# A change to a kernel

A Trainium2 kernel in raw Bass. Each change is traced through the code before it is run; then its result is given, and at the end why.

## The inputs

From the reference program:

~~~python
D_MODEL = 1024
BATCH = 1
SEQ = 128
DEPTH = 2
DEC_BATCH = 1
DEC_SEQ = 512
PAST_LEN = 128
GRID_W = 64
HEAD_DIM = 64
MLA_HEADS = 8
MLA_Q_LORA = 256
MLA_KV_LORA = 128
MLA_NOPE = 64
MLA_ROPE = 32
MLA_V = 64
SWA_HEADS = 4
SWA_KV_HEADS = 2
SWA_GROUP = SWA_HEADS // SWA_KV_HEADS
SWA_WINDOW = 128
SWA_BLOCK = 128
NA_HEADS = 4
NA_KH_MAX = 8
NA_KW = 16
N_GROUPS = 4
EXPERTS_PER_GROUP = 4
N_EXPERTS = N_GROUPS * EXPERTS_PER_GROUP
EXPERT_FF = 256
TOP_K = 2
N_MOD = 6
Q_BLOCK = 128
ROPE_THETA = 10000.0
EPS = 1e-6
MASK_VALUE = -1e30
MLA_SCALE = (MLA_NOPE + MLA_ROPE) ** -0.5
HEAD_SCALE = HEAD_DIM ** -0.5
MIX_WIDTH = MLA_HEADS * MLA_V + SWA_HEADS * HEAD_DIM + NA_HEADS * HEAD_DIM
IN_SWA = (SWA_HEADS + 2 * SWA_KV_HEADS) * HEAD_DIM
IN_NA = 3 * NA_HEADS * HEAD_DIM
D_IN = MLA_Q_LORA + MLA_KV_LORA + MLA_ROPE + IN_SWA + IN_NA
kernel_name = 'hybrid_dit_mla_swa_na_hmoe_step'
~~~

The reference program's inputs, by name, type and shape:

~~~text
x_prompt: float32 [1, 128, 1024]
x_sample: float32 [1, 512, 1024]
cache_mla_ckv: float32 [1, 2, 128, 128]
cache_mla_kpe: float32 [1, 2, 128, 32]
cache_swa_k: float32 [1, 2, 128, 2, 64]
cache_swa_v: float32 [1, 2, 128, 2, 64]
cache_na_k: float32 [1, 2, 128, 4, 64]
cache_na_v: float32 [1, 2, 128, 4, 64]
c: float32 [1, 1024]
c_ctx: float32 [1024]
w_mod: float32 [2, 1024, 6144]
b_mod: float32 [2, 6144]
norm1: float32 [2, 1024]
norm2: float32 [2, 1024]
w_in: float32 [2, 1024, 1696]
g_qa: float32 [2, 256]
w_uq: float32 [2, 256, 768]
g_kva: float32 [2, 128]
w_ukv: float32 [2, 128, 1024]
swa_sink: float32 [2, 4]
na_rpb: float32 [2, 4, 15, 31]
w_out: float32 [2, 1024, 1024]
w_router_grp: float32 [2, 1024, 4]
w_router_exp: float32 [2, 1024, 16]
w_gate: float32 [2, 16, 1024, 256]
w_up: float32 [2, 16, 1024, 256]
w_down: float32 [2, 16, 256, 1024]
norm_final: float32 [1024]
~~~

## The kernel

This version passes the check below. Parts that the changes do not touch are left out, as marked.

~~~python
from contextlib import ExitStack
import numpy as np
import concourse.bass as bass
from concourse import mybir
F32 = mybir.dt.float32
BF16 = mybir.dt.bfloat16
I32 = mybir.dt.int32
U32 = mybir.dt.uint32
ALU = mybir.AluOpType
ACT = mybir.ActivationFunctionType
AX = mybir.AxisListType
P = 128
D = 1024
KD = D // P
# ... lines 15 to 17 left out
TILES = 5
KVT = 6
TOK = TILES * P
# ... lines 21 to 23 left out
NE = 16
FF = 256
MLA_H, NOPE, ROPE, MV = 8, 64, 32, 64
QK = NOPE + ROPE
# ... lines 28 to 31 left out
RW = 24
MLA_SCALE = float(QK) ** -0.5
# ... lines 34 to 37 left out
LAST = TILES - 1
# ... lines 39 to 46 left out
LATE_LIST = [[(i, e) for i, n in enumerate(late) for e in range(2 - n, 2)] for late in LATE]
LATE_BANK = [[0, 2], [0, 4, 6, 2, 0]]
WHOLE = [[], [2, 4]]
# ... lines 50 to 55 stand in the diff
RPB_ROW = 64
def h2_no(L, i):
    return TILES * L + i + 1
# ... lines 59 to 62 left out
    for L in range(DEPTH):
# ... lines 64 to 72 left out
class Lane:
    def __init__(self, full, free):
        self.full, self.free = full, free
        self.number, self.freed, self.jobs, self.frees = {}, {}, 0, 0
    def take(self, pe, key, frees=1):
        if self.frees:
            pe.wait_ge(self.free, self.frees)
        self.jobs += 1
        self.frees += frees
        self.number[key] = self.jobs
        self.freed[key] = self.frees
    def __getitem__(self, key):
        return self.number[key]
def program(nc, t_in, t_out):
    with ExitStack() as ctx:
# ... lines 88 to 94 left out
        ring = sb("ring", [P, 4 * 8 * 512])
# ... lines 96 to 99 left out
        heads = big[:, 0:5120].rearrange("p (t n) -> p t n", t=TILES)
        hoT = big[:, 1024:6144].rearrange("p (t k n) -> p t k n", t=TILES, k=KD)
        mrow = sb("mrow", [P, 3, 512])
        wuq = sb("wuq", [P, 2, 768])
        wukv = sb("wukv", [P, 1024])
        wr = sb("wr", [P, KD, RW])
# ... lines 106 to 109 left out
        modc2 = sb("modc2", [P, 2, 2, KD])
        bwr = sb("bwr", [P, 2, RW])
# ... lines 112 to 115 left out
        cst, at = {}, 0
# ... lines 117 to 131 left out
        def place(at, *dims):
            n = int(np.prod(dims))
            assert at + n <= ARENA, (at, dims)
            a = arena[:, at:at + n]
            if len(dims) == 2:
                a = a.rearrange("p (a b) -> p a b", a=dims[0])
            return a, at + n
        cqT, o = place(0, 2, TOK)
# ... lines 140 to 156 left out
        y2, o = place(o, 2, D)
        junk7, o = place(o, 512)
        slot0 = [arena[:, i * 4096:(i + 1) * 4096].rearrange("p (k n) -> p k n", k=8) for i in range(4)]
        y1f, o = place(0, TILES, D)
        assert o <= A1
        y2f, o = place(A1 + 2 * D, TILES, D)
        assert o <= 4 * 4096 + 4 * D
# ... lines 164 to 166 left out
        pt2a, o = place(o, 3, 640)
        pt2 = [[big[:, 0:640], pt2a[:, 0]], [pt2a[:, 1], pt2a[:, 2]]]
        assert o <= BIAS
# ... lines 170 to 180 stand in the diff
        r_sum, o = place(o, TILES, NE)
        r_me, o = place(o, NE)
        r_pp, o = place(o, NE)
        r_oh, o = place(o, 2, NE)
        r_gi, o = place(o, 8)
        r_ei, o = place(o, 8)
        r_ix, o = place(o, 4)
# ... lines 188 to 199 stand in the diff
        dn2, o = place(WEIGHTS, 2048)
        exp3, o = place(o, 6144)
        xg, o = place(0, 2, D)
        xgT, o = place(o, 2, D)
# ... lines 204 to 206 left out
        yb, o = place(o, 2, D)
        P6_END = o
        rowG = arena[:, A1 - D:A1]
        oh, _ = place(A1 + 2 * D, TOK)
        gu_at = [ring[:, 0:4096], ring[:, 6144:10240], ring[:, 12288:16384], exp3[:, 0:4096]]
        dn_at = [ring[:, 4096:6144], ring[:, 10240:12288], dn2, exp3[:, 4096:6144]]
# ... lines 213 to 249 left out
        ps = ctx.enter_context(nc.psum_tensor("ps", [P, 8, 512], F32))
        def two(b, n=1024):
            return ps[:, b:b + 2, :].rearrange("p a b -> p (a b)")[:, 0:n]
        S = [Lane(sem(f"s{i}_full"), sem(f"s{i}_free")) for i in range(2)]
        T = Lane(sem("t_full"), sem("t_free"))
        O = Lane(sem("o_full"), sem("o_free"))
        M = Lane(sem("m_full"), sem("m_free"))
# ... lines 257 to 264 left out
        xh_in = sem("xh_in")
# ... lines 266 to 271 left out
        mods_out, rows_in, g1_in = sem("mods_out"), sem("rows_in"), sem("g1_in")
# ... lines 273 to 275 left out
        nmax_done, q_done = sem("nmax_done"), sem("q_done")
# ... lines 277 to 289 left out
        ov = [{n: sem(f"ov{L}_{n}") for n in ("x", "w", "xT", "xTe", "h", "sg", "hid", "hT", "hTe", "d", "y", "out", "zero", "full", "soon", "same")}
# ... lines 291 to 309 left out
        def then(eng, who, ins):
            steps[who] += 1
            ins.then_inc(step[who], 1)
            eng.wait_ge(step[who], steps[who])
# ... lines 314 to 380 left out
        def _(pe):
            def transpose(out, in_):
                return pe.transpose(out, in_, ident)
            def spin(b, n):
                for _ in range(n):
                    pe.matmul(ps[:, b, 0:256], zeros[:, 0:P], zeros[:, :], start=True, stop=True)
# ... lines 387 to 402 left out
            def mod_columns(L):
                M.take(pe, ("mc", L))
                pe.wait_ge(mods_done, 3 * L + 1)
                for c in range(4):
                    mm = transpose(ps[:, 7, c * P:(c + 1) * P], mrow[:, 0, c * P:(c + 1) * P])
                mm.then_inc(M.full, 1)
            def mod_columns2(L, g):
                M.take(pe, ("mc2", L, g))
                pe.wait_ge(mods_done, 3 * L + g + 1)
                for c in range(4):
                    mm = transpose(ps[:, 7, c * P:(c + 1) * P], mrow[:, g, c * P:(c + 1) * P])
                mm.then_inc(M.full, 1)
# ... lines 415 to 425 stand in the diff
                def scores(p, halves):
                    pr = pairs[p]
                    for h in halves:
                        S[h].take(pe, ("s", L, phase, p))
                    for n, (at, lo, hi) in enumerate(pr["k"]):
                        for h in halves:
                            mm = pe.matmul(two(2 * h)[:, at:at + hi - lo], queries(pr, h), keys(pr, h, lo, hi),
                                           start=(at % 512 == 0), stop=True, skip_group_check=True)
                            if n == len(pr["k"]) - 1:
                                mm.then_inc(S[h].full, 1)
# ... lines 436 to 444 left out
                def values(p):
                    pr = pairs[p]
                    O.take(pe, ("o", L, phase, p))
                    pe.wait_ge(T.free, T.freed[("p", L, phase, p, 1)])
# ... lines 449 to 454 left out
                for s in range(STEPS[phase]):
# ... lines 456 to 458 left out
                    if phase == 2:
                        if turning:
                            turn(s - 3, 0)
                        if s == 3:
                            spin(7, 3)
                        if s < len(pairs):
                            scores(s, (0, 1))
                        if s < 2:
                            spin(7, 4)
                        if turning:
                            turn(s - 3, 1)
                        if s == len(pairs) + 1:
                            for h in range(2):
                                pe.wait_ge(S[h].free, S[h].freed[("s", L, 2, len(pairs) - 1)])
                        if s > len(pairs):
                            spin(3, 1)
                    else:
# ... lines 476 to 483 stand in the diff
                        values(s - 4)
                    if phase == 2:
                        for g, at in enumerate(MOD_AT):
# ... lines 487 to 489 left out
                        for g in (1, 2):
                            if s == MOD_AT[g - 1] + 3:
                                mod_columns2(L, g)
# ... lines 493 to 500 stand in the diff
                pe.wait_ge(pick_done, TILES * L + i + 1)
                pe.matmul(ps[:, 6, 0:NE], upper, r_T, start=True, stop=False, skip_group_check=True)
                pe.matmul(ps[:, 6, 0:NE], ones, r_sum[:, i - 1, :] if i else cst["first"],
                          start=False, stop=True, skip_group_check=True).then_inc(O.full, 1)
            def ranks(L, s):
                for i in range(TILES):
                    if s - PROJ[i] == ROUTE[i] and i < LAST:
                        O.take(pe, ("rt", L, i))
                        pe.wait_ge(M.free, M.freed[("h2", L, i, 1)])
                        for k in range(KD):
                            mm = pe.matmul(ps[:, 6, 0:RW], h2T[:, k * P:(k + 1) * P], wr[:, k, :],
                                           start=(k == 0), stop=(k == KD - 1))
                        mm.then_inc(O.full, 1)
                    if s - PROJ[i] == POS[i]:
                        rank(L, i)
                        if i == LAST:
# ... lines 517 to 521 left out
                            for n, j in ((0, i), (1, 0)):
                                mm = pe.matmul(ps[:, 7, n * NE:(n + 1) * NE], ones, r_sum[:, j, :], start=(n == 0), stop=True,
                                               skip_group_check=True)
                            mm.then_inc(M.full, 1)
            def first_rows(L, i, half):
                if i == 0:
                    pe.wait_ge(S[half].free, S[half].freed[("s", L, 4, len(PAIRS[4]) - 1)])
                pe.wait_ge(oh_done, TILES * L + i + 1)
                pe.wait_ge(h_done, h2_no(L, i))
                for k in range(4):
                    at = (4 * half + k) * P
                    mm = pe.matmul(ps[:, 1 + 2 * half, k * P:(k + 1) * P], h2_rows(i)[:, at:at + P],
                                   oh[:, i * P:(i + 1) * P], start=(i == 0 and k == 0), stop=(i == LAST),
                                   skip_group_check=True)
                if i == LAST:
                    mm.then_inc((half_xT, e_xT)[half], 1)
            def beside(L, s):
                for i in range(TILES):
                    t, n = ORDER[i], s - PROJ[i]
                    if n == ROUTE[i] - 1 and i == LAST:
                        T.take(pe, ("rt", L, i))
                        pe.wait_ge(S[1].free, S[1].freed[("h2", L, i, 0)])
# ... lines 544 to 556 left out
                    if n in (OUT, OUT + 1):
# ... lines 558 to 562 left out
                        last = 4 * i + 3
                        assert PAIRS[4][last]["t"] == t
                        pe.wait_ge(O.free, O.freed[("o", L, 4, last)])
# ... lines 566 to 573 left out
                    if n == ROUTE[i] and i == LAST:
                        first_rows(L, 1, 0)
                        pe.wait_ge(M.free, M.freed[("h2", L, i, 1)])
# ... lines 577 to 600 left out
            for L in range(DEPTH):
# ... lines 602 to 610 left out
                def turn_proj(i):
# ... lines 612 to 621 left out
                    pe.wait_ge(S[1].free, S[1].freed[("in", L, i)])
# ... lines 623 to 629 left out
                for s in range(TILES + 1):
                    if s < TILES:
                        pe.wait_ge(T.free, T.freed[("h", L, s)])
                        for half in range(2):
# ... lines 634 to 642 left out
                            mm.then_inc(S[half].full, 1)
# ... lines 644 to 655 left out
                def uq(i):
                    t = ORDER[i]
                    T.take(pe, ("uq", L, i))
                    for n, w in ((0, 512), (512, 256)):
                        for k in range(2):
                            mm = pe.matmul(ps[:, 4 + n // 512, 0:w], cqT[:, k, t * P:(t + 1) * P], wuq[:, k, n:n + w],
                                           start=(k == 0), stop=(k == 1))
                    mm.then_inc(T.full, 1)
                def qturn(i):
                    S[i % 2].take(pe, ("qt", L, i))
                    pe.wait_ge(q_done, TILES * L + i + 1)
                    for h in range(MLA_H):
                        b = 2 * (i % 2) + h // 4
# ... lines 669 to 675 stand in the diff
                        for n, w in ((0, 512), (512, 256)):
                            mm = pe.matmul(ps[:, 2 * (i % 2) + n // 512, 0:w], wukv[:, i * P:(i + 1) * P],
                                           ckvT[:, n:n + w], start=True, stop=True)
                        mm.then_inc(S[i % 2].full, 1)
                    lane, b = ((O, 6), (M, 7))[i % 2]
# ... lines 681 to 687 stand in the diff
                meet(pe, "pe")
                attention(L, 4)
                E0 = NE * L
# ... lines 691 to 779 left out
                pe.wait_ge(M.free, M.freed[("late", L, L)])
# ... lines 781 to 823 left out
        def _(sp):
# ... lines 825 to 830 left out
            def small_loads(L):
                sp.dma_start(wuq[:, :, :], t_in["w_uq"][L].rearrange("(k p) n -> p k n", p=P)).then_inc(small_in, 16)
                sp.dma_start(wukv[:, :], t_in["w_ukv"][L]).then_inc(small_in, 16)
                sp.dma_start(wr[:, :, :], t_in["w_r"][L].rearrange("(k p) n -> p k n", p=P)).then_inc(small_in, 16)
# ... lines 835 to 838 left out
            def x_load(src, i):
                t = ORDER[i]
                sp.dma_start(x7[:, i, :], src[t * P:(t + 1) * P, :]).then_inc(x7_in[i], 16)
# ... lines 842 to 859 left out
            for L in range(DEPTH):
                w_out = t_in["w_out"][L].rearrange("(k p) n -> p k n", p=P)
                sp.wait_ge(post_done, TILES * L + 1)
                sp.wait_ge(S[1].free, S[1].freed[("in", L, 0)])
# ... lines 864 to 869 left out
                for half in range(2):
                    sp.wait_ge(S[half].full, S[half][("in", L, TILES - 1)])
# ... lines 872 to 884 left out
                for kind in range(2):
                    sp.dma_start(mods[kind, 2 * D:6 * D].rearrange("(g i n) -> i g n", g=2, i=4),
                                 mrow[kind:kind + 97:32, 1:3, :]).then_inc(mods_out, 16)
# ... lines 888 to 903 left out
                pass_by("sp")
                sp.wait_ge(mods_out, 32 * (L + 1))
                meet(sp, "sp")
# ... lines 907 to 913 stand in the diff
                    for half in range(2):
# ... lines 915 to 926 stand in the diff
                            for kind in (1, 0):
                                row_load(rowG2[:, kind, :], 5, kind, g2_in)
                    if i == LAST:
# ... lines 930 to 932 left out
                        sp.wait_ge(S[0].full, S[0][("out", L, i, 1)])
                        half_up_load(2, 2, 0)
                    sp.wait_ge(res_done, 2 * (TILES * L + i + 1))
                    sp.dma_start(xbuf[t * P:(t + 1) * P, :], heads[:, i, :]).then_inc(xs_out, 16)
                sp.wait_ge(hA_done, norm_no(L, 2, LAST))
# ... lines 938 to 1004 left out
        def _(act):
            def attention(L, phase):
                pairs = PAIRS[phase]
                base = PPL * L + PBASE[phase]
                def exps(p, h):
# ... lines 1010 to 1020 left out
                    else:
                        act.activation(buf[:, 0:w], two(2 * h, w), ACT.Exp, bias=stat["nm"][:, col], scale=1.0,
                                       accum_out=stat["sm"][:, col]).then_inc(S[h].free, 1)
                def copy(p, h):
# ... lines 1025 to 1029 left out
                    act.activation(pt[phase][p % 2][h][:, 0:a * P], two(4, a * P), ACT.Copy).then_inc(T.free, 1)
                def outputs(p):
                    pr = pairs[p]
                    act.wait_ge(O.full, O[("o", L, phase, p)])
                    act.activation(hoT[:, AT[pr["t"]], pr["chunk"], :], ps[:, 6, 0:P], ACT.Copy).then_inc(O.free, 1)
                for s in range(STEPS[phase]):
# ... lines 1036 to 1042 left out
                                exps(s, h)
                    else:
                        for h in range(2):
                            if turning:
# ... lines 1047 to 1056 stand in the diff
                    if n in (OUT + 2, OUT + 3):
                        half = n - OUT - 2
                        at = 18 * half + i
                        act.wait_ge(res_done, 2 * (TILES * L + i) + half + 1)
                        then(act, "act", act.activation(junk4.bitcast(BF16)[:, 0:512],
                                                        heads[:, i, half * 512:(half + 1) * 512], ACT.Square, scale=D ** -0.5,
# ... lines 1063 to 1065 left out
                    if n == TURN0[i]:
                        kind = int(ORDER[i] == 4)
# ... lines 1068 to 1072 left out
                        for k in range(4):
                            cp = act.activation(h2T[:, k * P:(k + 1) * P], ps[:, b, k * P:(k + 1) * P], ACT.Copy,
                                                scale=modc2[:, kind, 1, k:k + 1])
# ... lines 1076 to 1080 left out
            act.activation(sc[:, :, 0:1], cc[:, 0, :].unsqueeze(2), ACT.Silu).then_inc(sc_set, 1)
            act.activation(sc[:, :, 1:2], cc[:, 1, :].unsqueeze(2), ACT.Silu).then_inc(sc_set, 1)
            j7 = junk7.bitcast(BF16)
            def square(L, i):
# ... lines 1085 to 1090 left out
                act.activation(j7, x7[:, i, :], ACT.Square, scale=D ** -0.5, accum_out=ssq[:, i:i + 1]).then_inc(sq_done, 1)
# ... lines 1092 to 1109 left out
            for L in range(DEPTH):
# ... lines 1111 to 1113 left out
                for s in range(TILES + 1):
# ... lines 1115 to 1117 left out
                    if s < TILES:
# ... lines 1119 to 1122 left out
                        act.wait_ge(S[0].free, S[0].freed[("in", L, i)])
# ... lines 1124 to 1131 left out
                        act.wait_ge(S[1].full, S[1][("in", L, i)])
# ... lines 1133 to 1137 left out
                        act.activation(v_loc[:, kv, :], ps[:, 3, 0:384], ACT.Copy).then_inc(S[1].free, 1)
                    if s >= 1:
                        for i in ([5, 0] if s == 1 else [s - 1]):
# ... lines 1141 to 1143 left out
                            if i < 5:
                                t0 = ORDER[i] * P
                                act.activation(cqT[:, :, t0:t0 + P], ps[:, 4, 0:256].rearrange("p (k n) -> p k n", k=2), ACT.Copy)
                                act.activation(ckvT[:, k0:k0 + P], ps[:, 4, 256:384], ACT.Copy)
                            else:
                                act.activation(ckvT[:, k0:k0 + P], ps[:, 4, 0:P], ACT.Copy)
                            act.activation(kpeT[0:ROPE, k0:k0 + P], ps[0:ROPE, 4, 384:512], ACT.Copy).then_inc(T.free, 1)
                            act.wait_ge(O.full, O[("xn", L, i)])
                            kn = ps[:, 6, 256:512] if i < 5 else ps[:, 6, 0:256]
                            if i < 5:
                                act.activation(qn[:, :, t0:t0 + P], ps[:, 6, 0:256].rearrange("p (k n) -> p k n", k=2),
                                               ACT.Copy, scale=HEAD_SCALE)
                            act.activation(knT[:, :, k0:k0 + P], kn.rearrange("p (k n) -> p k n", k=2),
                                           ACT.Copy).then_inc(O.free, 1)
                if L > 0:
                    act.wait_ge(x7_out[TILES - 1], 16 * L)
# ... lines 1160 to 1170 stand in the diff
                        act.activation(kT[0:64, 2 * i, :], two(2, 768)[0:64], ACT.Copy)
                        act.activation(kT[0:64, 2 * i + 1, :], two(2, 768)[64:128], ACT.Copy).then_inc(S[1].free, 1)
# ... lines 1173 to 1179 stand in the diff
                                       ACT.Copy).then_inc(S[0].free, 1)
                meet(act, "act")
                attention(L, 4)
# ... lines 1183 to 1187 left out
                def x_copy(e, b, early):
# ... lines 1189 to 1191 left out
                    act.activation(xgT[:, b, 0:512], ps[:, 4, :], ACT.Copy).then_inc(e_xTa, 1)
# ... lines 1193 to 1196 left out
                act.activation(xgT[:, 0, 0:512], ps[:, 1, :], ACT.Copy).then_inc(e_xTa, 1)
# ... lines 1198 to 1211 left out
                with act.If(n_ov > 0):
                    with act.Fori(0, NOVF) as c:
# ... lines 1214 to 1216 left out
                        act.activation(xgT[:, 0, 512:1024], ps[:, 5, :], ACT.Copy).then_inc(ov[L]["xTe"], 1)
                        act.wait_ge(ov[L]["h"], n)
                        act.activation(sg[:, 0, :], ps[:, 0, 0:FF], ACT.Silu).then_inc(ov[L]["sg"], 1)
                if L == DEPTH - 1:
                    for i in range(TILES):
                        if i in WHOLE[L]:
                            act.wait_ge(late_full, 4 * L + 2 * i + 2)
                            src = two(LATE_BANK[L][i])
                        else:
                            act.wait_ge(comb_done, TILES * L + (0, 1, None, 2)[i] + 1)
                            src = x7[:, i, :]
# ... lines 1228 to 1232 left out
        def _(pool):
# ... lines 1234 to 1261 left out
            pool.memset(mrow[:, :, :], 0.0).then_inc(half_set, 1)
# ... lines 1263 to 1266 left out
            def bias_loads(L, g):
                bm = t_in["b_mod"][L].rearrange("(g i n) -> i g n", g=3, i=4)
                for i in range(4):
                    pool.dma_start(mrow[32 * i:32 * i + 2, g:g + 1, :],
                                   bm[i:i + 1, g:g + 1].broadcast_to([2, 1, 512])).then_inc(bmod_in, 16)
            def vector_loads(L):
                pool.dma_start(gqa[:, :], t_in["g_qa"][L:L + 1, :].broadcast_to([P, 256])).then_inc(vec_in, 16)
# ... lines 1274 to 1277 left out
            for L in range(DEPTH):
# ... lines 1279 to 1352 left out
                if L == DEPTH - 1:
                    pool.dma_start(nrm[:, :], t_in["norm_final"].unsqueeze(0).broadcast_to([P, D])).then_inc(nrm_in, 16)
# ... lines 1355 to 1405 left out
        def _(dve):
            TT, TS, STT = dve.tensor_tensor, dve.tensor_scalar, dve.scalar_tensor_tensor
            def mod_rows(L, g):
                dve.wait_ge(M.full, M[("mod", L, g)])
                dve.wait_ge(bmod_in, 192 if L == 0 else 192 * L + (64 if g == 0 else 192))
                TT(mrow[:, g, :], ps[:, 7, :], mrow[:, g, :], ALU.add).then_inc(mods_done, 1)
                dve.wait_ge(mods_done, 3 * L + g + 1)
                dve.sem_inc(M.free, 1)
            def mod_columns(L):
# ... lines 1415 to 1417 left out
                for r in range(2):
                    last = dve.tensor_copy(modc[:, r].rearrange("p v (a c) -> p c (v a)", a=2), columns[:, :, :, r])
# ... lines 1420 to 1423 left out
            def mod_columns2(L, g):
# ... lines 1425 to 1427 left out
                for r in range(2):
                    last = dve.tensor_copy(modc2[:, r, g - 1, :].rearrange("p (a c) -> p c a", a=2), columns[:, :, a:a + 2, r])
                then(dve, "dve", last)
                dve.sem_inc(M.free, 1)
                if g == 1:
                    dve.sem_inc(mc2_done, 1)
                else:
                    STT(modc2[:, :, 1, :], modc2[:, :, 1, :], 1.0, n2c[:, L:L + 1, :].broadcast_to([P, 2, KD]), ALU.add,
# ... lines 1436 to 1444 stand in the diff
            def add_soon(L, i, j, cols=slice(0, D)):
                if j == 0 and cols.start == 0:
                    dve.wait_ge(x7_in[i], 16 * (L + 2))
                    dve.wait_ge(y_in[i], 32 * (L + 1))
                return STT(x7[:, i, cols], soon_y[L][i][j][:, cols], soon_w[:, ORDER[i], j:j + 1], x7[:, i, cols],
                           ALU.mult, ALU.add)
            def add_late(L, i):
                for n in range(2):
                    cols = slice(n * 512, (n + 1) * 512)
                    dve.wait_ge(late_full, 4 * L + 2 * i + n + 1)
                    last = TT(x7[:, i, cols], x7[:, i, cols], ps[:, LATE_BANK[L][i] + n, :], ALU.add)
                last.then_inc(comb_done, 1)
# ... lines 1457 to 1476 left out
            def add_x(L, i, b):
                dve.wait_ge(x7_in[i], 16 * (L + 2))
                STT(x7[:, i, :], b, wts[:, ORDER[i], 0:1], x7[:, i, :], ALU.mult, ALU.add).then_inc(comb_done, 1)
# ... lines 1480 to 1497 left out
            def rope(x, cos, sin, tmp, heads, dim):
# ... lines 1499 to 1507 left out
                for j in range(2):
                    o = halves(tmp[:, 1, 0:n], j).rearrange("p (h a) d -> p h a d", a=2)
                    i = halves(x, 1 - j).rearrange("p (h a) d -> p h a d", a=2)
                    last = TT(o, i, table(sin, j), ALU.mult)
                then(dve, "dve", last)
                return TT(x, tmp[:, 0, 0:n], tmp[:, 1, 0:n], ALU.add)
            def attention(L, phase):
                pairs = PAIRS[phase]
                base = PPL * L + PBASE[phase]
                def maximum(p, h):
                    pr, w, col = pairs[p], pairs[p]["n"] * P, column(p, h)
                    dve.wait_ge(S[h].full, S[h][("s", L, phase, p)])
                    src = two(2 * h, w)
                    mx, m2, nm = (stat[n][:, col] for n in ("mx", "m2", "nm"))
                    if pr["kind"] == "mla":
                        dve.tensor_reduce(nm, src, AX.X, ALU.max, negate=True).then_inc(nmax_done, 1)
# ... lines 1524 to 1529 left out
                    if pr["kind"] == "na":
                        dve.wait_ge(bias_done, 4 * L + pr["heads"][h] + 1)
# ... lines 1532 to 1535 left out
                    dve.sem_inc(S[h].free, 1)
# ... lines 1537 to 1544 left out
                def normalise(p):
# ... lines 1546 to 1548 left out
                    else:
                        for h in range(2):
                            dve.wait_ge(S[h].free, S[h].freed[("s", L, phase, p)])
                    two_cols = slice(2 * (p % 4), 2 * (p % 4) + 2)
                    then(dve, "dve", dve.reciprocal(stat["ri"][:, two_cols], stat["sm"][:, two_cols]))
                    for h in range(2):
                        buf = pb[phase][:, p % DEEP, h, 0:w]
# ... lines 1556 to 1563 stand in the diff
                        if s < len(pairs):
# ... lines 1565 to 1570 stand in the diff
                        normalise(s - 1)
                    if phase == 4 and s >= 1:
                        beside(L, s - 1)
# ... lines 1574 to 1582 left out
            def projected(L, s):
                for i in range(TILES):
                    t, n = ORDER[i], s - PROJ[i]
                    if n in (OUT, OUT + 1):
                        half = n - OUT
                        cols = slice(half * 512, (half + 1) * 512)
                        lane, b = out_bank(i, half)
# ... lines 1590 to 1596 stand in the diff
                        TT(h2T[:, 512:1024].rearrange("p (k n) -> p k n", k=4), ps[:, 7, :].rearrange("p (k n) -> p k n", k=4),
                           modc2[:, int(t == 4), 1, 4:8].unsqueeze(2).broadcast_to([P, 4, P]), ALU.mult).then_inc(M.free, 1)
            def logits(L, i):
                t = ORDER[i]
# ... lines 1601 to 1603 left out
                STT(r_lg[:, t, :], ps[:, b, 0:RW], rsd[:, i:i + 1], bwr[:, int(t == 4), :], ALU.mult,
                    ALU.add).then_inc(lg_done, 1)
# ... lines 1606 to 1649 left out
            def place_rows(L, i):
                t = ORDER[i]
                dve.wait_ge(O.full, O[("pos", L, i)])
                for j in range(2):
                    last = dve.tensor_tensor_reduce((r_me, r_pp)[j], ps[:, 6, 0:NE], r_oh[:, j, :], 1.0, 0.0, ALU.mult, ALU.add,
# ... lines 1655 to 1658 left out
            def beside(L, s):
                if 1 <= s - PROJ[0] <= 4:
                    kind, half = ((1, 0), (1, 1), (0, 0), (0, 1))[s - PROJ[0] - 1]
                    cols = slice(half * 512, (half + 1) * 512)
                    if s == PROJ[0] + 1:
                        dve.wait_ge(rows_in, 64 * (L + 1))
                        dve.wait_ge(nrm_in, 16 * (L + 1))
                    go(STT(rowA2[:, kind, cols], rowA2[:, kind, cols], 1.0, nrm[:, cols], ALU.add, ALU.mult))
                for i in range(TILES):
                    t, n = ORDER[i], s - PROJ[i]
                    kind = int(t == 4)
                    if n in (OUT, OUT + 1):
                        half = n - OUT
                        cols = slice(half * 512, (half + 1) * 512)
                        dve.wait_ge(xh_in, 16 * (2 * (TILES * L + i) + half + 1))
                        TT(heads[:, i, cols], heads[:, i, cols], xh, ALU.add).then_inc(res_done, 1)
                for i in range(TILES):
                    t, n = ORDER[i], s - PROJ[i]
                    kind = int(t == 4)
                    if n == TURN1[i]:
# ... lines 1679 to 1681 left out
                        TT(h2_rows(i), heads[:, i, :], rowA2[:, kind, :], ALU.mult).then_inc(hA_done, 1)
# ... lines 1683 to 1685 left out
                    if n == ROUTE[i]:
# ... lines 1687 to 1692 left out
                        STT(h2_rows(i), h2_rows(i), rsd[:, i:i + 1], rowB2[kind], ALU.mult, ALU.add).then_inc(h_done, 1)
# ... lines 1694 to 1698 left out
            c32, s32 = (cst[n].rearrange("p (t d) -> p t d", t=4) for n in ("cos32", "sin32"))
            c64, s64 = (cst[n].rearrange("p (t d) -> p t d", t=4) for n in ("cos64", "sin64"))
            dve.wait_ge(half_set, 2)
            for L in range(DEPTH):
# ... lines 1703 to 1720 left out
                for s in range(TILES + 1):
                    if s < TILES:
                        i = s
                        q = proj[:, i % 2, :]
                        dve.wait_ge(S[0].full, S[0][("in", L, i)])
# ... lines 1726 to 1730 left out
                        dve.tensor_copy(q[:, 416:800], ps[:, 1, 0:384]).then_inc(S[0].free, 1)
                        dve.wait_ge(S[0].free, S[0].freed[("in", L, i)])
# ... lines 1733 to 1746 left out
                    if s >= 1:
                        for i in ([5, 0] if s == 1 else [s - 1]):
                            kv = 4 if i == 5 else (5 if ORDER[i] == 4 else ORDER[i])
                            dve.wait_ge(T.full, T[("xp", L, i)])
                            if i < 5:
                                t0 = ORDER[i] * P
# ... lines 1753 to 1761 left out
                for h in range(MLA_H):
                    dve.tensor_copy(kT[64:96, h, :], kpeT[0:ROPE, :])
                for i in range(TILES + 1):
                    if i in (0, 2):
                        dve.wait_ge(S[0].full, S[0][("uk", L, i)])
                        dve.tensor_copy(kT[0:64, 2 * i, :], two(0, 768)[0:64])
                        dve.tensor_copy(kT[0:64, 2 * i + 1, :], two(0, 768)[64:128]).then_inc(S[0].free, 1)
# ... lines 1769 to 1793 stand in the diff
                meet(dve, "dve")
                attention(L, 4)
                E0 = NE * L
# ... lines 1797 to 1801 left out
                def gate(e, b):
                    dve.wait_ge(e_sg, E0 + e + 1)
                    TT(hid[:, b, :], sg[:, b, :], ps[:, b, FF:2 * FF], ALU.mult).then_inc(e_hid, 1)
# ... lines 1805 to 1894 left out
                with dve.If(n_ov > 0):
# ... lines 1896 to 1904 left out
                    for r in range(L + 1):
                        last = dve.memset(late_round(L, r), 0.0)
                    last.then_inc(ov[L]["zero"], 1)
                    dve.tensor_copy(soon_w, late_w).then_inc(ov[L]["full"], 1)
# ... lines 1909 to 1912 left out
                def final(i):
# ... lines 1914 to 1916 left out
                    src = two(LATE_BANK[L][i]) if i in WHOLE[L] else x7[:, i, :]
# ... lines 1918 to 1947 left out
    before = np.where(key >= query, 0, far)
    after = np.where(key <= query, 0, far)
# ... lines 1950 to 1967 left out
        half = dim // 4
# ... lines 1969 to 2022 left out
~~~

## The check

Each version is built for the chip and then run in the instruction-level simulator with its race detector on. The run must end, and the outputs must be finite and agree with the reference within bounds. A version can fail by a data race, a semaphore race, a deadlock, NaN or inf, wrong values, a read of memory that it has not written, or a refusal by the build. The simulator fills memory that was never written with NaN and refuses most reads of bytes that still belong to an earlier tile. The race detector takes semaphore waits and drains, with what follows from them, as order. Queue order serves between TensorE's matmuls and transposes, except in the row-tile case below; on another engine it does not order a compute instruction's write after an earlier compute instruction's read, whatever the distance. It also counts as data races, when nothing orders them, two engines on one PSUM bank and 32-partition quadrant, reads included; two matmuls from different row tiles of one tiling mode into one bank and quadrant; and two Pool instructions in which different Q7 cores both read or both write the same 16 partitions, the cores being counted from each operand's start partition. A wait on an engine's compute instruction covers its earlier compute instructions. Most reads of SBUF or PSUM bytes last written under another tensor's name are refused, padding included.

## Change 1, to the kernel above

~~~diff
--- before.py
+++ after.py
@@ -50,6 +50,10 @@
 ORDER = [4, 0, 1, 2, 3]
 AT = [ORDER.index(t) for t in range(TILES)]
 MOD_AT = (3, 10, 17)
+EARLY = 2
+BESIDE = {(0, 0): ("uqA", 2), (0, 1): ("uqB", 2), (1, 0): ("uqA", 3), (1, 1): ("uqB", 3),
+          (2, 0): ("qtA", 2), (2, 1): ("qtB", 2), (3, 0): ("qtA", 3), (3, 1): ("qtB", 3),
+          (4, 0): ("uqA", 4), (4, 1): ("uqB", 4), (5, 1): ("bw", 0), (6, 0): ("qtA", 4), (6, 1): ("qtB", 4)}
 CHUNKS = [(0, 416), (416, 384), (800, 512), (1312, 384)]
 C_CQ, C_CKV, C_KPE, C_QS, C_KS, C_QN, C_KN = 0, 256, 384, 416, 672, 800, 1056
 PW = 1312
@@ -170,11 +174,11 @@
         qT, o = place(A0, 8, TOK)
         kT, o = place(o, 8, KEYS)
         v_mla, A3 = place(o, KVT, 512)
-        qt, o = place(A3, 2, 768)
-        rq, o = place(o, 2, 256)
+        qt = mrow[:, :, :].rearrange("p a b -> p (a b)").rearrange("p (a b) -> p a b", a=2)
         pb4 = ring[:, 0:5120].rearrange("p (a b n) -> p a b n", a=DEEP, b=2)
         pt4a, o = place(A3, 4, 640)
         pt4 = [[pt4a[:, 0], pt4a[:, 1]], [pt4a[:, 2], pt4a[:, 3]]]
+        rq, _ = place(o, 2, 256)
         h2T, o = place(o, D)
         junk4, o = place(o, 256)
         r_T, o = place(o, NE)
@@ -188,12 +192,13 @@
         r_s, o = place(o, 2)
         r_q, o = place(o, TILES)
         gi, ei = r_gi.bitcast(U32), r_ei.bitcast(U32)
-        rowG1, o = place(0, 2, D)
-        xh, o = place(o, 512)
-        r_lg, o = place(o, TILES, RW)
+        xh, o = place(0, 512)
+        rowG1_latent, o = place(2 * TOK, D)
+        r_lg, o = place(2 * D + 512, TILES, RW)
         r_g8, o = place(o, TILES, 8)
         r_e8, o = place(o, TILES, 8)
         assert o <= A0
+        rowG1 = [rowG1_latent, ring[:, 5120:6144]]
         rowA2 = ring[:, 6144:8192].rearrange("p (a b) -> p a b", a=2)
         rowB2 = [wukv[:, :], wuq[:, :, :].rearrange("p a b -> p (a b)")[:, 0:D]]
         WEIGHTS = ARENA - 2048 - 6144
@@ -415,11 +420,30 @@
             def shift_logits(L):
                 M.take(pe, ("bw", L))
                 pe.wait_ge(mc2_done, 2 * (L + 1))
-                for kind in range(2):
-                    for k in range(KD):
-                        mm = pe.matmul(ps[:, 7, kind * RW:(kind + 1) * RW], modc2[:, kind, 0, k:k + 1].broadcast_to([P, P]),
-                                       wr[:, k, :], start=(k == 0), stop=(k == KD - 1), skip_group_check=True)
+                for k in range(KD):
+                    for kind in range(2):
+                        mm = pe.matmul(ps[64 * kind:64 * kind + 64, 7, 0:RW], modc2[:, kind, 0, k:k + 1].broadcast_to([P, 64]),
+                                       wr[:, k, :], start=(k == 0), stop=(k == KD - 1))
                 mm.then_inc(M.full, 1)
+            def late_query(L, s, h):
+                what, i = BESIDE.get((s, h), (None, 0))
+                if what == "bw":
+                    shift_logits(L)
+                if what in ("uqA", "uqB"):
+                    n, w = {"uqA": (0, 512), "uqB": (512, 256)}[what]
+                    t = ORDER[i]
+                    M.take(pe, (what, L, i))
+                    for k in range(2):
+                        mm = pe.matmul(ps[:, 7, 0:w], cqT[:, k, t * P:(t + 1) * P], wuq[:, k, n:n + w],
+                                       start=(k == 0), stop=(k == 1))
+                    mm.then_inc(M.full, 1)
+                if what in ("qtA", "qtB"):
+                    h0 = {"qtA": 0, "qtB": 4}[what]
+                    M.take(pe, (what, L, i))
+                    pe.wait_ge(q_done, TILES * L + i + 1)
+                    for j in range(4):
+                        mm = transpose(ps[0:QK, 7, j * P:(j + 1) * P], qt[:, i % 2, (h0 + j) * QK:(h0 + j + 1) * QK])
+                    mm.then_inc(M.full, 1)
             def attention(L, phase):
                 pairs = PAIRS[phase]
                 base = PPL * L + PBASE[phase]
@@ -476,8 +500,7 @@
                         for h in range(2):
                             if s < len(pairs):
                                 scores(s, (h,))
-                                if s == 0:
-                                    spin(7, 2)
+                            late_query(L, s, h)
                             if turning:
                                 turn(s - 3, h)
                     if 4 <= s < len(pairs) + 4:
@@ -493,8 +516,6 @@
                         if s == MOD_AT[2] + 3 and L < DEPTH - 1:
                             mod_columns(L + 1)
                     if phase == 4:
-                        if s == 1:
-                            shift_logits(L)
                         beside(L, s)
             def rank(L, i):
                 O.take(pe, ("pos", L, i))
@@ -669,7 +690,7 @@
                         mm = transpose(ps[0:QK, b, (h % 4) * P:(h % 4 + 1) * P], qt[:, i % 2, h * QK:(h + 1) * QK])
                     mm.then_inc(S[i % 2].full, 1)
                 for i in range(TILES + 1):
-                    if i < TILES:
+                    if i < EARLY:
                         uq(i)
                     if i < 4:
                         S[i % 2].take(pe, ("uk", L, i))
@@ -681,7 +702,7 @@
                     lane.take(pe, ("uv", L, i))
                     pe.matmul(ps[:, b, :], ckvT[:, i * P:(i + 1) * P], wukv[:, 512:1024],
                               start=True, stop=True).then_inc(lane.full, 1)
-                    if i >= 1:
+                    if 1 <= i <= EARLY:
                         qturn(i - 1)
                 pe.wait_ge(M.free, M.freed[("uv", L, TILES)])
                 spin(7, 3)
@@ -907,7 +928,7 @@
                 def row_load(dst, vec, kind, done):
                     sp.dma_start(dst, mods[kind:kind + 1, vec * D:(vec + 1) * D].broadcast_to([P, D])).then_inc(done, 16)
                 for kind in (1, 0):
-                    row_load(rowG1[:, kind, :], 2, kind, g1_in)
+                    row_load(rowG1[kind], 2, kind, g1_in)
                 src = t_in["x0"] if L == 0 else xbuf
                 for i in range(TILES):
                     t = ORDER[i]
@@ -915,12 +936,14 @@
                         n = 2 * (TILES * L + i) + half
                         if i or half:
                             sp.wait_ge(res_done, n)
-                        sp.dma_start(xh, src[t * P:(t + 1) * P, half * 512:(half + 1) * 512]).then_inc(xh_in, 16)
                         if i == half == 0:
                             for kind in (1, 0):
                                 row_load(rowA2[:, kind, :], 4, kind, rows_in)
-                            for kind in (1, 0):
-                                row_load(rowB2[kind], 3, kind, rows_in)
+                            row_load(rowB2[0], 3, 0, rows_in)
+                            sp.wait_ge(M.full, M[("uqB", L, LAST)])
+                        sp.dma_start(xh, src[t * P:(t + 1) * P, half * 512:(half + 1) * 512]).then_inc(xh_in, 16)
+                        if i == half == 0:
+                            row_load(rowB2[1], 3, 1, rows_in)
                         if (i, half) == (LAST, 0):
                             for h in range(2):
                                 sp.wait_ge(S[h].full, S[h][("s", L, 4, len(PAIRS[4]) - 1)])
@@ -1047,10 +1070,27 @@
                                 copy(s - 3, h)
                             if s < len(pairs):
                                 exps(s, h)
+                            late_query(L, s, h)
                     if 4 <= s < len(pairs) + 4:
                         outputs(s - 4)
                     if phase == 4:
                         beside(L, s)
+            def late_query(L, s, h):
+                what, i = BESIDE.get((s, h), (None, 0))
+                if what in ("uqA", "uqB"):
+                    n, w = {"uqA": (0, 512), "uqB": (512, 256)}[what]
+                    act.wait_ge(M.full, M[(what, L, i)])
+                    if what == "uqA":
+                        if i - 2 < EARLY:
+                            act.wait_ge(S[i % 2].full, S[i % 2][("qt", L, i - 2)])
+                        else:
+                            act.wait_ge(M.full, M[("qtB", L, i - 2)])
+                    act.activation(qt[:, i % 2, n:n + w], ps[:, 7, 0:w], ACT.Copy, scale=MLA_SCALE).then_inc(M.free, 1)
+                if what == "qtA":
+                    t0 = ORDER[i] * P
+                    act.wait_ge(M.full, M[(what, L, i)])
+                    act.activation(qT[0:QK, 0:4, t0:t0 + P], ps[0:QK, 7, :].rearrange("p (h n) -> p h n", h=4),
+                                   ACT.Copy).then_inc(M.free, 1)
             def beside(L, s):
                 for i in range(TILES):
                     n = s - PROJ[i]
@@ -1160,11 +1200,10 @@
                 meet(act, "act")
                 attention(L, 2)
                 meet(act, "act")
+                act.wait_ge(mods_out, 32 * (L + 1))
                 for i in range(TILES + 1):
-                    if i < TILES:
+                    if i < EARLY:
                         act.wait_ge(T.full, T[("uq", L, i)])
-                        if i >= 2:
-                            act.wait_ge(S[i % 2].full, S[i % 2][("qt", L, i - 2)])
                         act.activation(qt[:, i % 2, :], two(4, 768), ACT.Copy, scale=MLA_SCALE).then_inc(T.free, 1)
                     if i in (1, 3):
                         act.wait_ge(S[1].full, S[1][("uk", L, i)])
@@ -1173,7 +1212,7 @@
                     if i % 2 == 0:
                         act.wait_ge(O.full, O[("uv", L, i)])
                         act.activation(v_mla[:, i, :], ps[:, 6, :], ACT.Copy).then_inc(O.free, 1)
-                    if i >= 1 and (i - 1) % 2 == 0:
+                    if i == 1:
                         t0 = ORDER[i - 1] * P
                         act.wait_ge(S[0].full, S[0][("qt", L, i - 1)])
                         act.activation(qT[0:QK, :, t0:t0 + P], two(0)[0:QK].rearrange("p (h n) -> p h n", h=8),
@@ -1436,9 +1475,39 @@
                         ALU.mult).then_inc(mc2_done, 1)
             def shift_logits(L):
                 dve.wait_ge(M.full, M[("bw", L)])
-                then(dve, "dve", TT(bwr[:, :, :], ps[:, 7, 0:2 * RW].rearrange("p (a b) -> p a b", a=2),
-                                    cst["pad"].unsqueeze(1).broadcast_to([P, 2, RW]), ALU.add))
+                half = P // 2
+                for kind in range(2):
+                    src = ps[kind * half:(kind + 1) * half, 7, 0:RW]
+                    for at in (0, half):
+                        last = TT(bwr[at:at + half, kind, :], src, cst["pad"][kind * half:(kind + 1) * half], ALU.add)
+                then(dve, "dve", last)
                 dve.sem_inc(M.free, 1)
+            def rope_query(L, i):
+                t = ORDER[i]
+                x = qt[:, i % 2, :].rearrange("p (h d) -> p h d", h=MLA_H)[:, :, NOPE:QK]
+                dve.wait_ge(q_done, TILES * L + i)
+                t1 = rq[:, 0, :].rearrange("p (h d) -> p h d", h=MLA_H)
+                t2 = rq[:, 1, :].rearrange("p (h d) -> p h d", h=MLA_H)
+                TT(t1, x, c32[:, t, :].unsqueeze(1).broadcast_to([P, MLA_H, ROPE]), ALU.mult)
+                for ax in range(2):
+                    for j in range(2):
+                        o0, i0 = 16 * ax + 8 * j, 16 * ax + 8 * (1 - j)
+                        last = TT(t2[:, :, o0:o0 + 8], x[:, :, i0:i0 + 8],
+                                  s32[:, t, o0:o0 + 8].unsqueeze(1).broadcast_to([P, MLA_H, 8]), ALU.mult)
+                then(dve, "dve", last)
+                TT(x, t1, t2, ALU.add).then_inc(q_done, 1)
+            def late_query(L, s, h):
+                what, i = BESIDE.get((s, h), (None, 0))
+                if what == "bw":
+                    shift_logits(L)
+                if what == "uqB":
+                    dve.wait_ge(M.free, M.freed[(what, L, i)])
+                    rope_query(L, i)
+                if what == "qtB":
+                    t0 = ORDER[i] * P
+                    dve.wait_ge(M.full, M[(what, L, i)])
+                    dve.tensor_copy(qT[0:QK, 4:8, t0:t0 + P],
+                                    ps[0:QK, 7, :].rearrange("p (h n) -> p h n", h=4)).then_inc(M.free, 1)
             def blend(L, i, a, b):
                 dve.wait_ge(y_in[i], 32 * (L + 1))
                 then(dve, "dve", STT(b, b, wts[:, ORDER[i], 1:2], a, ALU.mult, ALU.add))
@@ -1556,8 +1625,6 @@
                         TS(buf, buf, stat["ri"][:, column(p, h)], None, ALU.mult).then_inc(pn_done, 1)
                 for s in range(STEPS[phase] + 1):
                     turning = 3 <= s < len(pairs) + 3
-                    if phase == 4 and s == 2:
-                        shift_logits(L)
                     if phase == 4 and s >= 1:
                         ranked(L, s - 1)
                     for h in range(2):
@@ -1565,6 +1632,8 @@
                             maximum(s, h)
                         if turning and phase == 4:
                             copy(s - 3, h)
+                        if phase == 4:
+                            late_query(L, s, h)
                     if phase == 4 and s >= 1:
                         projected(L, s - 1)
                     if 1 <= s <= len(pairs):
@@ -1590,7 +1659,7 @@
                         dve.wait_ge(lane.full, lane[("out", L, i, half)])
                         if (i, half) == (0, 0):
                             dve.wait_ge(g1_in, 32 * (L + 1))
-                        then(dve, "dve", TT(heads[:, i, cols], ps[:, b, :], rowG1[:, int(t == 4), cols], ALU.mult))
+                        then(dve, "dve", TT(heads[:, i, cols], ps[:, b, :], rowG1[int(t == 4)][:, cols], ALU.mult))
                         dve.sem_inc(lane.free, 1)
                     if n == TURN1[i]:
                         dve.wait_ge(M.full, M[("h2", L, i, 1)])
@@ -1769,25 +1838,13 @@
                     if i % 2 == 1:
                         dve.wait_ge(M.full, M[("uv", L, i)])
                         dve.tensor_copy(v_mla[:, i, :], ps[:, 7, :]).then_inc(M.free, 1)
-                    if i < TILES:
+                    if i < EARLY:
                         dve.wait_ge(T.free, T.freed[("uq", L, i)])
-                        t = ORDER[i]
-                        if t == 4:
+                        if ORDER[i] == 4:
                             dve.sem_inc(q_done, 1)
                         else:
-                            x = qt[:, i % 2, :].rearrange("p (h d) -> p h d", h=MLA_H)[:, :, NOPE:QK]
-                            dve.wait_ge(q_done, TILES * L + i)
-                            t1 = rq[:, 0, :].rearrange("p (h d) -> p h d", h=MLA_H)
-                            t2 = rq[:, 1, :].rearrange("p (h d) -> p h d", h=MLA_H)
-                            TT(t1, x, c32[:, t, :].unsqueeze(1).broadcast_to([P, MLA_H, ROPE]), ALU.mult)
-                            for ax in range(2):
-                                for j in range(2):
-                                    o0, i0 = 16 * ax + 8 * j, 16 * ax + 8 * (1 - j)
-                                    last = TT(t2[:, :, o0:o0 + 8], x[:, :, i0:i0 + 8],
-                                              s32[:, t, o0:o0 + 8].unsqueeze(1).broadcast_to([P, MLA_H, 8]), ALU.mult)
-                            then(dve, "dve", last)
-                            TT(x, t1, t2, ALU.add).then_inc(q_done, 1)
-                    if i >= 1 and (i - 1) % 2 == 1:
+                            rope_query(L, i)
+                    if i == 2:
                         t0 = ORDER[i - 1] * P
                         dve.wait_ge(S[1].full, S[1][("qt", L, i - 1)])
                         dve.tensor_copy(qT[0:QK, :, t0:t0 + P], two(2)[0:QK].rearrange("p (h n) -> p h n", h=8)).then_inc(S[1].free, 1)
~~~

### Trace

1. The diff in order.
- Constants: `EARLY = 2` and the `BESIDE` map of (s, h) to a job.
- Arena: `qt` becomes a view of `mrow` (3·512 = 2·768 = 1536). `rq` follows `pt4a` and shares its start with `h2T`. `xh` goes to 0, `rowG1` to arena 1280..2304 and ring 5120..6144; `r_lg` stays at 2560.
- PE: `shift_logits` uses partition halves of bank 7. `late_query` uses bank 7 and lane M. `spin(7, 2)` goes. `uq` and `qturn` run early only for i = 0, 1.
- SP: `rowG1[kind]`; `xh` and `rowB2[1]` load after M.full of uqB 4.
- ACT: `late_query`, a wait on `mods_out`, shortened early loop.
- DVE: four `TT` for `bwr`, `rope_query`, `late_query`, shortened early loop.

2. Early loop. PE takes S0 uk0; S1 uk1, S0 qt0; S0 uk2, S1 qt1; S1 uk3. ACT frees uk1, qt0 (`if i == 1`) and uk3; DVE frees uk0, uk2 and qt1 (`if i == 2`). Every take has one free. The removed slot wait applied only from i = 2, and those tiles have left this loop. T gets two takes and two ACT frees. This part closes.

3. Lane M by hand in attention 4. PE jobs: (0,0) uqA2, (0,1) uqB2, (1,·) uq3, (2,·) qt2, (3,·) qt3, (4,·) uq4, (5,1) bw, (6,·) qt4. ACT frees uqA, uqB and qtA; DVE frees qtB and bw. Each take waits for all earlier frees, so bank 7 never has two engines and no M.free value can be met by a different increment. The first `values` is at s = 4, pair 3 finishes at s = 7, so no projection of tile 0 can take M before these jobs.

4. Can PE and ACT block each other? At s = 3, h = 1, PE issues scores, then qtB3, whose take needs ACT's qtA3 copy. ACT reaches that after copy(0,0) and exps(3,0); turn(0,0) was issued by PE at (3,0). At (4,0) PE needs DVE's qtB3 free, which follows DVE's maximum(3,1), fed by the scores issued at (3,1). At (0,1) DVE waits for ACT's uqB2, which comes after exps(0,1), whose `nmax_done` came from maximum(0,1) just before. At (5,1) and (6,0) the same order holds. No cycle.

5. `q_done`. Tiles 0 and 1 make it 5L+2. Rope for 2 waits for 5L+2 and makes 5L+3, which qtA2 waits for. Tiles 3 and 4 give 5L+4 and 5L+5, the latter at (4,1) before qtA4 at (6,0). This wait also orders reuse of `rq`, since the last reader of `rq` increments `q_done`. DVE waits for `M.freed[uqB]`; that ACT increment covers the earlier uqA copy, so head 5 (columns 480..576), split at 512, is complete.

6. Reuse of `qt` slots. uqA2 waits for S0.full of qt0, uqA3 for S1.full of qt1, uqA4 for M.full of qtB2. PE reached these transposes after the ropes. The uqB copy follows on ACT behind the same wait.

7. Do scores read tile 2's `qT` before it is written? The printed assert puts tile i's last pair at 4i+3, so tile 2 starts at pair 8 and tile 4 at 16. The S take for a later pair waits for the previous ACT exps, which comes after ACT's qtA copy and, through `nmax_done`, after DVE's qtB copy. Both halves are ordered.

8. Is `cqT` or `wuq` overwritten early? `cqT` is 0..1280. `xh` (0..512) and `rowB2[1]` (in `wuq`) load after `sp.wait_ge(M.full, M[("uqB", L, LAST)])`, the last read of both. The latent rowG1 half starts exactly at 1280; the ckvT and kpeT readers precede the meet. It ends at 2304, below `r_lg` at 2560. `rowB2[0]` is `wukv`, read only before the meet. `rows_in` still totals 64 per layer.

9. `rowG1[1]` in ring 5120..6144 lies between `pb4` (to 5120) and `rowA2` (from 6144). `dn_at[0]` covers 4096..6144, but kind 1 is read only for t == 4, tile 0; the `pb4` reads that also hold back that buffer last to pair 19. `g1_in` still counts two loads.

10. `rq` at the start of `h2T` is last used at (4,1); `h2T` is first written after tile 0's projection, whose `res_done` from DVE comes later. `pt4a` no longer meets `qt` or `rq`.

11. `shift_logits`. Kind 0 writes partitions 0..63, kind 1 writes 64..127, both with all 128 rows of K, so they are column tiles, not row tiles. The Trainium skill's PSUM page says a starting matmul clears bits only in the bank and the quadrants it writes, so interleaved groups keep their sums. `skip_group_check` is gone; the groups share no quadrant. All 64 output rows are equal, and four `TT` fill both halves of `bwr` for both kinds. Each has one PSUM and one SBUF input on the same start partition. `then` on the last covers the earlier three before M is freed.

12. `mrow` as `qt`. Phase 2 ends its column transposes before the meet, and ACT waits for `mods_out >= 32*(L+1)`, the full count of both stores. `mod_columns(L + 1)` reads group 0 in phase 2 as well. The memset zeros vanish, but finite leftovers in unused partitions only reach unused transpose columns. The open point is when Pool issues `bias_loads(1, 1)` and `(1, 2)`. The thresholds ask for 384 only in layer 1, and the issuing lines are left out, so nothing printed places them beside attention 4.

13. Operands: ACT and DVE read PSUM and write SBUF, and bank widths stay at 512 or below. The moved names are views of tensors written before their first read. The riskiest access is ACT's `qt` write over `mrow`, closed on the printed lines by the meet and the `mods_out` wait, with the unseen Pool bias loads as residual risk. The forecast is a pass.

Verdict before the run: it passes the check (chance of passing: 66 in 100).

### Result

The version passed the check. It also gave the right result on a Trainium2 chip.

## Why change 1 passed

A near version failed with a data race:

~~~text
RaceCondition: Single-core race (core 0)
WRITE(wuq) without proper synchronization with prior op READ(wuq) which is PE instruction #849, but this WRITE is only synchronized with PE instructions through #847. The current op is SDMA packets on HWDGE queue of SP (qSPDynamicHW) engines 0,1,2,3,4,5,6,7,8,9,10,11,12,13,14,15 (#78 on engine 0).
Prior Instruction I-1159 :  PE Matmult wait:S[m_free]>=11 out=[dt.float32@ps_set+3584:[[4096, 128], [1, 512]]] in=[dt.float32@wuq_set:[[1536, 128], [1, 512]], dt.float32@arena_set+128:[[21184, 128], [1, 128]]] start_tensor_calc=True stop_tensor_calc=False tile_size=(128, 128) tile_position=(0, 0) 
[cut]
~~~

From that version to this one:

~~~diff
--- before.py
+++ after.py
@@ -193,10 +193,9 @@
         r_q, o = place(o, TILES)
         gi, ei = r_gi.bitcast(U32), r_ei.bitcast(U32)
-        r_lg, o = place(0, TILES, RW)
+        xh, o = place(0, 512)
+        rowG1_latent, o = place(2 * TOK, D)
+        r_lg, o = place(2 * D + 512, TILES, RW)
         r_g8, o = place(o, TILES, 8)
         r_e8, o = place(o, TILES, 8)
-        assert o <= 2 * TOK
-        rowG1_latent, o = place(2 * TOK, D)
-        xh, o = place(o, 512)
         assert o <= A0
         rowG1 = [rowG1_latent, ring[:, 5120:6144]]
@@ -938,10 +937,12 @@
                         if i or half:
                             sp.wait_ge(res_done, n)
-                        sp.dma_start(xh, src[t * P:(t + 1) * P, half * 512:(half + 1) * 512]).then_inc(xh_in, 16)
                         if i == half == 0:
                             for kind in (1, 0):
                                 row_load(rowA2[:, kind, :], 4, kind, rows_in)
-                            for kind in (1, 0):
-                                row_load(rowB2[kind], 3, kind, rows_in)
+                            row_load(rowB2[0], 3, 0, rows_in)
+                            sp.wait_ge(M.full, M[("uqB", L, LAST)])
+                        sp.dma_start(xh, src[t * P:(t + 1) * P, half * 512:(half + 1) * 512]).then_inc(xh_in, 16)
+                        if i == half == 0:
+                            row_load(rowB2[1], 3, 1, rows_in)
                         if (i, half) == (LAST, 0):
                             for h in range(2):
~~~

The easiest place to break is `wuq`. Change 1 moves the query projections of tiles 2 to 4 past the last `meet`, while SP reuses `wuq` as `rowB2[1]` inside attention 4.

In the near version, SP issued both `rowB2` loads in one loop with no wait on those projections. The message names the reader: a PE matmul into `ps+3584` (3584/512 = bank 7), 512 columns, from `wuq` column 0 and `arena+128`. That is `uqA` with k = 0 and t = 1, so i = 2, the first late job. The write, a DMA on SP's queue, is ordered only with PE through #847, and the read is #849. The message does not name the DMA's source; it is likely `row_load(rowB2[1], 3, 1, rows_in)`.

This version puts `sp.wait_ge(M.full, M[("uqB", L, LAST)])` before that load. `uqB` of tile 4 at (4, 1) is the last read of `wuq` and of `cqT`. By the check's text, a wait on an engine's compute instruction covers its earlier compute instructions. The same wait covers `xh`, now at arena 0..512 inside `cqT` (0..1280). `rowB2[0]` lies in `wukv`, last read before the meet, and may load earlier.

The rule, from the message and the check, is that a DMA write needs a wait that covers the earlier PE read.

The trace in hindsight. The forecast was right. Step 8 decided it: it names the SP wait as following the last read of both `cqT` and `wuq`. Step 13 ranked the `mrow` reuse as riskiest, while the near run failed at `wuq`, which step 8 had already closed. Steps 3, 4, 9, 10 and 12 rest partly on left-out lines: the projection schedule, the copies of phase 4, the load of `dn_at[0]`, the first write of `h2T`, and Pool's bias loads. The pass settles the doubt of step 12 for the simulator's check; the chip run shows a right result, not the absence of every race.

To carry over. When reads of a weight buffer are moved past a barrier, check each DMA that reuses the buffer after that barrier for a wait on the last moved read.
